# A change to a kernel

A Trainium2 kernel in raw Bass for eight cores. Each change is traced through the code before it is run; then its result is given, and at the end why.

## The inputs

From the reference program:

~~~python
D_MODEL = 1024
BATCH = 1
SEQ = 512
DEPTH = 2
N_HEADS = 16
D_NOPE = 64
D_V = 64
D_CQ = 256
D_CKV = 128
IDX_HEADS = 8
IDX_DIM = 64
TOPK_MAX = 256
Q_BLOCK = 128
W_IN_COLS = D_CQ + D_CKV + IDX_DIM + IDX_HEADS
CONV_WIDTH = 31
D_FF = 4 * D_MODEL
NUM_BUCKETS = 32
MAX_EXACT = 16
MAX_DISTANCE = 128
EPS = 1e-6
N_ATTN_LAYERS = (DEPTH + 1) // 2
N_CONV_LAYERS = DEPTH // 2
kernel_name = "dsa_conformer_interleaved_hybrid"
_drawn_inputs = setup_inputs
def setup_inputs(seed: int = 0) -> dict:
    key = jax.random.key(seed)
    ks = iter(jax.random.split(key, 32))
    nrm = lambda shape, scale: jax.random.normal(next(ks), shape, jnp.float32) * scale
    gain = lambda shape: 1.0 + 0.05 * jax.random.normal(next(ks), shape, jnp.float32)
    nA, nB, D = N_ATTN_LAYERS, N_CONV_LAYERS, D_MODEL
    return {
        "x": nrm((BATCH, SEQ, D), 1.0),
        "norm_mix": gain((DEPTH, D)),
        "norm_mlp": gain((DEPTH, D)),
        "norm_final": gain((D,)),
        "rel_bias": nrm((NUM_BUCKETS, N_HEADS), 0.5),
        "attn_w_in": nrm((nA, D, W_IN_COLS), D ** -0.5),
        "attn_q_norm": gain((nA, D_CQ)),
        "attn_kv_norm": gain((nA, D_CKV)),
        "attn_kidx_norm": gain((nA, IDX_DIM)),
        "attn_w_qidx": nrm((nA, D_CQ, IDX_HEADS * IDX_DIM), D_CQ ** -0.5),
        "attn_w_uq": nrm((nA, D_CQ, N_HEADS * D_NOPE), D_CQ ** -0.5),
        "attn_w_uk": nrm((nA, D_CKV, N_HEADS, D_NOPE), D_CKV ** -0.5),
        "attn_w_uv": nrm((nA, D_CKV, N_HEADS, D_V), D_CKV ** -0.5),
        "attn_w_o": nrm((nA, N_HEADS * D_V, D), (N_HEADS * D_V) ** -0.5),
        "conv_w_pw1": nrm((nB, D, 2 * D), D ** -0.5),
        "conv_b_pw1": nrm((nB, 2 * D), 0.02),
        "conv_w_dw": nrm((nB, CONV_WIDTH, D), CONV_WIDTH ** -0.5),
        "conv_b_dw": nrm((nB, D), 0.02),
        "conv_ln_g": gain((nB, D)),
        "conv_ln_b": nrm((nB, D), 0.02),
        "conv_w_pw2": nrm((nB, D, D), D ** -0.5),
        "conv_b_pw2": nrm((nB, D), 0.02),
        "mlp_w_up": nrm((DEPTH, D, D_FF), D ** -0.5),
        "mlp_w_down": nrm((DEPTH, D_FF, D), D_FF ** -0.5),
    }
def setup_inputs(seed=0):
    import zlib
    import numpy as np
    out = dict(_drawn_inputs(seed))
    spreads = {}
    factors = {'attn_kv_norm': 3.133,
     'conv_b_pw1': 6.557,
     'conv_b_dw': 3.889,
     'conv_ln_b': 7.811,
     'conv_b_pw2': 4.455,
     'conv_ln_g': 3.833}
    for name, (base, spread) in spreads.items():
        noise = np.random.default_rng([zlib.crc32(name.encode()), seed]).standard_normal(out[name].shape)
        drawn = base * np.exp(spread * noise) if base else spread * noise
        out[name] = __import__('jax').numpy.asarray(drawn.astype(out[name].dtype))
    for name, factor in factors.items():
        out[name] = (out[name] * factor).astype(out[name].dtype)
    return out
~~~

## The kernel

This version passes the check below. Parts that the changes do not touch are left out, as marked.

~~~python
from contextlib import ExitStack
import concourse.bass as bass
from concourse import mybir
from concourse.alu_op_type import AluOpType as ALU
F32 = mybir.dt.float32
ACT = mybir.ActivationFunctionType
AXIS = mybir.AxisListType
CORES = 8
P = 128
SEQ, D, D_FF = 512, 1024, 4096
KT = D // P
HEADS, D_HEAD = 16, 64
# ... lines 13 to 19 stand in the diff
EPS = 1e-6
MASKED, NOT_YET, TAKEN = -1e30, -3e38, -3.4e38
OWN = SEQ // CORES
HALO = 32
ROWS = OWN + HALO
KB = SEQ // P
NEAR = SEQ - ROWS - MAX_DISTANCE
BAND = SEQ - NEAR
REV = ROWS - 1 + BAND
X_PARTS = ((0, 1), (1, 2), (2, 4), (4, 6), (6, 7), (7, 8))
X_PART = tuple(i for i, (first, end) in enumerate(X_PARTS) for _ in range(first, end))
# ... lines 31 to 38 left out
RING, EARLY = 18, 10
def mlp_chunk(layer, kind, j):
    first = (C_MLP0, C_MLP1)[layer]
    if kind == "up":
        return first + (4 * j if j < 2 else 8 * j - 8)
    return first + min(8 * j + 12, 8 * GROUPS - 4 * (GROUPS - j))
V_MIX0, V_MLP0, V_MIX1, V_MLP1, V_QN, V_BDW, V_LNG, V_LNB, V_DW = 0, 8, 16, 24, 32, 34, 42, 50, 58
# ... lines 46 to 60 stand in the diff
    with ctx:
        def sb(name, shape, dt=F32):
            return ctx.enter_context(nc.sbuf_tensor(name, shape, dt))
        def sem(name):
            return ctx.enter_context(nc.semaphore(name))
        ring = sb("ring", [P, RING, CHUNK])
        attn_b = sb("attn_b", [P, 4096])
# ... lines 68 to 74 stand in the diff
        ps = ctx.enter_context(nc.psum_tensor("ps", [P, 8, 512], F32))
        def tiles(ap, n):
            return ap.rearrange("p (k n) -> p k n", n=n)
        attn_a = ring[:, EARLY:RING, :].rearrange("p c n -> p (c n)")
        band = tiles(attn_a[0:ROWS, 0:HEADS * BAND], BAND)
# ... lines 80 to 95 stand in the diff
        caus = sc[0:ROWS, 4608:5120]
        rows_rsum = tiles(sc[:, 512:704], ROWS)
        sqk, ssum = tiles(sc[:, 0:1024], SEQ), sc[:, 1024:1536]
        junk = sc[:, 2304:3328]
        relb, onehot, revs = sc[0:NB, 3328:3344], sc[0:NB, 3344:3344 + REV], sc[0:HEADS, 3840:3840 + REV]
# ... lines 101 to 108 left out
        uT, conv, dev, dsq = tiles(sc[:, 4096:4864], ROWS), sc[:, 0:512], sc[:, 512:1024], sc[:, 1024:1536]
        act_taps, tap_sums, products = ([t[:, 512 * i:512 * i + 512].rearrange("p (m j n) -> p m j n", m=2, n=OWN) for i in r]
                                        for t, r in ((attn_b, range(ACT_PLACES)), (attn_b, range(ACT_PLACES, ACT_PLACES + 2)),
                                                     (sa, range(2))))
        z, sz, squares = sc[:, 2560:3072], sc[:, 3072:3584], sc[:, 2560:3584]
# ... lines 114 to 121 stand in the diff
        rsum = tiles(sc[0:ROWS, 704:960], P)
        ms, rr = [small[0:ROWS, 120 + i:121 + i] for i in range(4)], [small[0:ROWS, 124 + i:125 + i] for i in range(4)]
# ... lines 124 to 144 stand in the diff
                "halo_mm", "chain", "glu_mm", "glu_own_rdy", "glu_halo_rdy", "gate_rdy", "u_rdy", "ut_mm", "tap", "mean_mm",
                "dev_rdy", "dsq_rdy", "var_mm", "z_rdy", "silu_rdy", "table_rdy", "act_taps_rdy",
                "conv_rdy", "val_mm", "val_rdy", "inv_rdy", "root_rdy", "ones_rdy", "y_rdy", "nfin_in",
                "batch_summed", "parts_rdy", "pick_rdy", "pick_mm", "rr2_rdy"))
        x_in = [sem(f"x_in{i}") for i in range(len(X_PARTS))]
        ring_in = [sem(f"ring_in{i}") for i in range(RING)]
        def col(v, k=0):
            return vec[:, v + k:v + k + 1]
# ... lines 153 to 165 left out
        def slot_free(sp, c):
            if c >= RING:
                sp.wait_ge(used, c - RING + 1)
            elif c >= EARLY + 6:
                sp.wait_ge(pv_mm, HEADS // 2)
# ... lines 171 to 189 stand in the diff
            sp.dma_start(rev_dram.ap(), revs).then_inc(rev_out, 16)
            sp.wait_ge(rev_out, 16)
            skewed = bass.AP(tensor=rev_dram, offset=0, ap=[[1, ROWS], [REV, HEADS], [1, BAND]])
            sp.dma_start(band[:, :, :], skewed).then_inc(band_in, 16)
            for c in range(CHUNKS):
                slot_free(sp, c)
                sp.dma_start(at(c), weights[c]).then_inc(ring_in[c % RING], 16)
                if c == C_MLP0 + 12:
                    sp.wait_ge(x_rdy, 2)
                    sp.dma_start(bp2, b_pw2).then_inc(bias_in, 16)
                    sp.dma_start(nfin, norm_final.to_broadcast([OWN, D])).then_inc(nfin_in, 16)
            sp.wait_ge(y_rdy, 2)
            sp.dma_start(out, y).then_inc(out_done, 16)
            sp.wait_ge(out_done, 16)
        @block.gpsimd
        def _(pool):
            pool.memset(ident[:, :], 0.0).then_inc(const_rdy, 1)
            pool.memset(ones[:, :], 1.0).then_inc(const_rdy, 1)
            pool.wait_ge(const_rdy, 2)
            pool.affine_select(out=ident[:, :], in_=ident[:, :], compare_op=ALU.not_equal, fill=1.0, base=0,
                               pattern=[[-1, P]], channel_multiplier=1).then_inc(const_rdy, 1)
            for k in range(KT):
                pool.wait_ge(sqk_rdy, k + 1)
                if k == 0:
                    pool.tensor_scalar(ssum, sqk[:, 0, :], 1.0, 1.0, ALU.mult, ALU.mult).then_inc(ssum_add, 1)
# ... lines 215 to 220 stand in the diff
                pool.tensor_tensor(lg[:, h, NEAR:SEQ], lg[:, h, NEAR:SEQ], band[:, h, :], ALU.add).then_inc(bias_added, 1)
        @block.scalar
        def _(act):
            roots = [0]
            def square_root(dst, src):
                roots[0] += 1
                act.wait_ge(inv_rdy, roots[0])
                act.activation(dst, src, ACT.Sqrt).then_inc(root_rdy, 1)
            act.dma_start(gain[:, :], first_gain).then_inc(gain_in, 16)
            act.dma_start(relb, rel_bias).then_inc(rel_in, 16)
            act.dma_start(onehot, buckets).then_inc(rel_in, 16)
            def load_table(function):
                tables[0] += 1
                act.activation(small[:, 231:232], ones[:, 0:1], function).then_inc(table_rdy, 1)
# ... lines 235 to 296 stand in the diff
                    act.activation(lg[:, t, :], lg[:, t, :], ACT.Exp, bias=nmax[:, t:t + 1],
                                   accum_out=sums[:, t:t + 1]).then_inc(ex_rdy, 1)
                h = t - 2
                if h >= 0:
# ... lines 301 to 303 left out
                    act.activation(pT[:, h % 4, :], ps[:, h % 2, 0:KB * ROWS], ACT.Copy).then_inc(pt_rdy, 1)
            def norm_stat(n, rows):
                act.wait_ge(x_rdy, 2 * n + 2)
                act.activation(squares[0:rows, :] if n else junk[0:rows, :], x[0:rows, :], ACT.Square, scale=D ** -0.5,
                               accum_out=ms[n][0:rows, :]).then_inc(ss_rdy, 1)
# ... lines 309 to 354 left out
            def multiply_taps(g, number):
# ... lines 356 to 358 left out
                for m in range(2):
                    for j in range(BATCH):
                        i = BATCH * number + j
                        last = act.activation(act_taps[batch % ACT_PLACES][:, m, j, :], uT[:, 2 * g + m, i:i + OWN], ACT.Identity,
                                              scale=col(V_DW, TAPS * (2 * g + m) + i), bias=0.0 if i else col(V_BDW, 2 * g + m))
# ... lines 364 to 388 left out
            for half in range(2):
                t = slice(512 * half, 512 * half + 512)
                act.wait_ge(x_rdy, 7 + half)
                act.activation(last_squares[:, half, :], x[0:OWN, t], ACT.Square, scale=D ** -0.5,
                               accum_out=ms3[half]).then_inc(ss_rdy, 1)
            square_root(root10[0:OWN, 0:1], inv10[0:OWN, 0:1])
            act.wait_ge(rr_rdy, 5)
            act.activation(y[:, 512:1024], y[:, 512:1024], ACT.Copy, scale=rr[3][0:OWN, :]).then_inc(y_rdy, 1)
        @block.vector
        def _(dve):
            links = [0]
            def link(ins):
                links[0] += 1
                ins.then_inc(chain, 1)
                dve.wait_ge(chain, links[0])
            roots = [0]
            def inverse_root(dst, v, i, y, t):
                roots[0] += 1
                dve.reciprocal(i, v).then_inc(inv_rdy, 1)
                dve.wait_ge(root_rdy, roots[0])
                link(dve.tensor_tensor(t, y, y, ALU.mult))
                link(dve.tensor_tensor(t, t, v, ALU.mult))
                link(dve.tensor_scalar(t, t, -0.5, 1.5, ALU.mult, ALU.add))
                return dve.tensor_tensor(dst, y, t, ALU.mult)
            def row_inverse_root(dst, mean_square, rows):
# ... lines 414 to 422 stand in the diff
                pick_rdy, 1)
            dve.tensor_copy(tiles(pick[OWN:ROWS, :], HALO),
# ... lines 425 to 470 stand in the diff
                dve.match_replace(score, m8, score, TAKEN).then_inc(taken, 1)
                dve.wait_ge(taken, 2 * r + 2)
            dve.tensor_scalar(score, score, TAKEN, MASKED, ALU.not_equal, ALU.mult).then_inc(mask_rdy, 1)
            dve.wait_ge(mask_rdy, 1)
            dve.tensor_tensor(score, score, caus, ALU.add).then_inc(mask_rdy, 1)
            dve.wait_ge(mask_rdy, 2)
            for t in range(HEADS + 4):
                if t < HEADS:
# ... lines 479 to 482 left out
                    dve.tensor_scalar(nmax[:, t:t + 1], rmax[:, t:t + 1], -1.0, None, ALU.mult).then_inc(nm_rdy, 1)
# ... lines 484 to 558 left out
            def multiply(g, number):
                dst = products[number % 2] if number else tap_sums[g % 2]
                i = VECTOR_BATCHES[number]
                dve.tensor_tensor(dst[:, :, 0:min(BATCH, TAPS - i), :], *windows(g, i), ALU.mult).then_inc(tap, 1)
            def add(g, number, after):
# ... lines 564 to 622 left out
            for half in range(2):
                t = slice(512 * half, 512 * half + 512)
                dve.scalar_tensor_tensor(x[0:OWN, t], own_half(half), rr[2][0:OWN, :], x[0:OWN, t], ALU.mult,
                                         ALU.add).then_inc(x_rdy, 1)
            dve.wait_ge(nfin_in, 16)
            for half in range(2):
                t = slice(512 * half, 512 * half + 512)
                dve.wait_ge(x_rdy, 7 + half)
                last = dve.tensor_tensor(y[:, t], x[0:OWN, t], nfin[:, t], ALU.mult)
# ... lines 632 to 636 left out
            dve.tensor_scalar(y[:, 0:512], y[:, 0:512], rr[3][0:OWN, :], None, ALU.mult).then_inc(y_rdy, 1)
        @block.tensor
        def _(pe):
            def keep_clock(pause, bank):
                for _ in range(PAUSES[pause]):
# ... lines 642 to 678 stand in the diff
                                         stop=k == 1)
# ... lines 680 to 726 stand in the diff
            def values(pair):
                pe.wait_ge(pt_rdy, 2 * pair + 2)
                if pair >= 2:
                    pe.wait_ge(o_rdy, pair - 1)
# ... lines 731 to 737 left out
            def inverse_sums(pair):
# ... lines 739 to 741 left out
                pe.transpose(ps[:, 4 + pair % 2, 0:ROWS], rsum[:, pair % 2, :], ident[0:ROWS, 0:ROWS]).then_inc(ot_mm, 1)
# ... lines 743 to 753 left out
            def out_rows(pair, rows):
                w, first, last = tiles(at(C_WO + pair // 2), D)[:, pair % 2, :], pair == 0, pair == KT - 1
# ... lines 756 to 831 left out
            def mlp(layer):
# ... lines 833 to 853 left out
                def own_side(j, f):
                    first = P * (f % 4) + OWN * (f // 4)
                    return hid_own[j % 2][:, first:first + OWN]
                def halo_side(j, f):
                    first = P * (f % 2) + HALO * (f // 2)
# ... lines 859 to 908 left out
            def by_channel(g):
# ... lines 910 to 913 left out
                dst = values_and_gates(g)
# ... lines 915 to 969 left out
def kernel(**inputs):
# ... lines 971 to 976 left out
    def by_partition(w):
        return _np.ascontiguousarray(w.reshape(-1, P, w.shape[-1]).transpose(1, 0, 2))
# ... lines 979 to 993 left out
    def cols(v):
        return v.reshape(-1, P).T
    w_in = a["attn_w_in"][0]
    c_q, c_kv, k_idx, w_idx = _np.split(w_in, [D_CQ, D_CQ + D_CKV, D_CQ + D_CKV + IDX_DIM], axis=1)
    vectors = [cols(a["norm_mix"][0]), cols(a["norm_mlp"][0]), cols(a["norm_mix"][1]), cols(a["norm_mlp"][1]),
# ... lines 999 to 1002 left out
    near = NB // 2
    large = near + (_np.log(_np.maximum(dist, 1).astype(_np.float32) / near) / _np.float32(_math.log(MAX_DISTANCE / near))
                    * (NB - near)).astype(_np.int32)
    bucket = _np.where(dist < near, dist, _np.minimum(large, NB - 1))
# ... lines 1007 to 1019 stand in the diff
    for core in range(CORES):
        newest = OWN * core + OWN - 1
        keys = _np.zeros((SEQ, D), _np.float32)
        keys[SEQ - 1 - newest:] = xs[:newest + 1]
        own = _np.ascontiguousarray(keys[::-1][:ROWS])
# ... lines 1025 to 1035 stand in the diff
    program(nc, *args)
    r = _run(nc, maps, core_ids=list(range(CORES)))
    return _np.concatenate([r.results[c]["out"][::-1] for c in range(CORES)])[None]
~~~

## The check

Each version is built for the chip and then run in the instruction-level simulator with its race detector on. The run must end, and the outputs must be finite and agree with the reference within bounds. A version can fail by a data race, a semaphore race, a deadlock, NaN or inf, wrong values, a read of memory that it has not written, or a refusal by the build. The simulator fills memory that was never written with NaN and refuses most reads of bytes that still belong to an earlier tile. The race detector takes semaphore waits and drains, with what follows from them, as order. Queue order serves between TensorE's matmuls and transposes, except in the row-tile case below; on another engine it does not order a compute instruction's write after an earlier compute instruction's read, whatever the distance. It also counts as data races, when nothing orders them, two engines on one PSUM bank and 32-partition quadrant, reads included; two matmuls from different row tiles of one tiling mode into one bank and quadrant; and two Pool instructions in which different Q7 cores both read or both write the same 16 partitions, the cores being counted from each operand's start partition. A wait on an engine's compute instruction covers its earlier compute instructions. Most reads of SBUF or PSUM bytes last written under another tensor's name are refused, padding included.

## Change 1, to the kernel above

~~~diff
--- before.py
+++ after.py
@@ -13,7 +13,9 @@
 D_CQ, D_CKV = 256, 128
 IDX_HEADS, IDX_DIM = 8, 64
 W_IN = D_CQ + D_CKV + IDX_DIM + IDX_HEADS
-KV_COLS, OWN_COLS = D_CKV + IDX_DIM, D_CQ + IDX_HEADS
+KW_COLS = IDX_DIM + IDX_HEADS
+Q_COLS = KW_COLS + D_CQ
+G_QN, G_KIN, G_COLS = KT, KT + 2, KT + 3
 TOPK = min(256, SEQ // 4)
 NB, MAX_DISTANCE = 32, 128
 TAPS = 31
@@ -46,15 +48,17 @@
 V_KVN = V_DW + KT * TAPS
 V_KIN, V_PW1 = V_KVN + 1, V_KVN + 2
 V_HALO, V_ALL = V_PW1 + 2 * KT, V_PW1 + 2 * KT + 1
+SCORE_BANKS, LATENT_BANKS = (6, 7, 0, 1), (1, 0, 4, 3)
+VALUE_ORDER = tuple((kb, part) for part in range(2) for kb in range(KB))
 UNITS, BATCH, ACT_BATCHES, ACT_PLACES = 4, 4, 3, 6
 ACT_TAPS = BATCH * ACT_BATCHES
 VECTOR_BATCHES = tuple(range(ACT_TAPS, TAPS, BATCH))
 V_STEPS = 2 * len(VECTOR_BATCHES) - 1
 HALF = KT // 2
-PAUSES = {"first inputs": 8, "projection norms": 9, "key latents": 4, "index queries": 2, "exponentials": 8,
+PAUSES = {"first inputs": 8, "exponentials": 8,
           "first probabilities": 3, "deviations": 5, "gated rows": 14, "second pointwise sums": 8,
           "attention's sums": 6, "first MLP's sums": 4}
-def program(nc, keys_t, own_x, causal, first_gain, vectors, w_in, rel_bias, buckets, w_qidx, w_uq, w_uk, w_uv,
+def program(nc, first_in, own_x, causal, first_gain, vectors, rel_bias, buckets, w_qidx, w_uq, w_uk, w_uv,
             b_pw2, norm_final, weights, out):
     rev_dram = nc.dram_tensor("reversed_bias", (HEADS, REV), F32, kind="Internal")
     ctx = ExitStack()
@@ -68,7 +72,7 @@
         sa = sb("sa", [P, 4096])
         sc = sb("sc", [P, 5120])
         x = sb("x", [ROWS, D])
-        vec, gain = sb("vec", [P, V_ALL]), sb("gain", [P, KT])
+        vec, gain = sb("vec", [P, V_ALL]), sb("gain", [P, G_COLS])
         ident = sb("ident", [P, P])
         ones = sb("ones", [P, P])
         pick, small = sb("pick", [ROWS, P]), sb("small", [P, 240])
@@ -80,16 +84,17 @@
         ckv = tiles(attn_a[:, 3584:4096], P)
         lg = tiles(attn_a[0:ROWS, 4096:4096 + HEADS * SEQ], SEQ)
         val = tiles(attn_a[:, 12288:16384], HEADS * D_HEAD)
-        xkT, win = tiles(attn_a[:, 4096:8192], SEQ), tiles(attn_a[:, 8192:8192 + KT * W_IN], W_IN)
+        xin = tiles(attn_a[:, 4096:4096 + KT * (SEQ + W_IN)], SEQ + W_IN)
+        xkT, win = xin[:, :, 0:SEQ], xin[:, :, SEQ:SEQ + W_IN]
         wqidx, wuq = tiles(attn_a[:, 12288:13312], 512), tiles(attn_a[:, 13312:15360], 1024)
-        xoT = tiles(attn_a[:, 15360:15360 + KT * ROWS], ROWS)
         def own_keys(k):
             last = xkT[:, k, SEQ - 1:SEQ]
             return bass.AP(tensor=last.tensor, offset=last.offset, ap=[last.ap[0], [-1, ROWS]])
         wuk, wuv = tiles(attn_b[:, 0:1024], P), attn_b[:, 1024:2048]
         qlT, ckvT = tiles(attn_b[:, 2048:3584], ROWS), attn_b[:, 3584:4096]
         qiT, qhT, cqT = tiles(sa[:, 0:384], ROWS), tiles(sa[:, 384:1152], ROWS), tiles(sa[:, 1152:1344], ROWS)
-        cq, kid, kidT = sa[0:ROWS, 1344:1600], tiles(sa[:, 1600:2112], P), sa[:, 2112:2624]
+        wT, ksq, kidT = sa[IDX_DIM:KW_COLS, 1344:1344 + ROWS], sa[0:IDX_DIM, 1600:2112], sa[:, 2112:2624]
+        cqsq, rdiag, kvsq = sc[:, 1728:1920], tiles(attn_b[:, 2048:2560], P), tiles(attn_b[:, 2560:3072], P)
         relu_s = tiles(sa[0:ROWS, 2624:3648], SEQ)
         score = sc[0:ROWS, 0:512]
         pT, oT = tiles(sc[:, 1536:3072], KB * ROWS), tiles(sc[:, 3840:4608], ROWS)
@@ -114,8 +119,9 @@
         x3g = tiles(sc[:, 1536:2048], OWN)
         last_squares = tiles(sc[0:OWN, 0:1024], 512)
         y = sc[0:OWN, 3584:4608]
-        v5, ms9, v10, r10 = small[:, 0:5], small[:, 5:14], small[:, 14:24], small[:, 24:34]
-        sso = small[0:ROWS, 34:35]
+        ss5, ms5, v5, r5, y5, t5 = (small[:, 5 * i:5 * i + 5] for i in range(6))
+        ksum, v4, r4, y4, t4 = (small[:, 128 + 4 * i:132 + 4 * i] for i in range(5))
+        exponent, v10 = small[:, 32:37], small[:, 148:149]
         wsc = small[0:ROWS, 40:48]
         m8 = small[0:ROWS, 48:56]
         rmax, nmax, sums = (small[0:ROWS, 56 + 16 * i:72 + 16 * i] for i in range(3))
@@ -124,21 +130,23 @@
         ms3 = [small[0:OWN, 222 + i:223 + i] for i in range(2)]
         mean, rr2, rr_parts = small[:, 128:192], small[:, 232:234], small[0:ROWS, 234:236]
         inv, root, step = (sc[:, 1536 + OWN * i:1536 + OWN * i + OWN] for i in range(3))
-        inv10, root10, step10 = (small[:, 192 + 10 * i:202 + 10 * i] for i in range(3))
+        inv10, root10, step10 = (small[:, 192 + i:193 + i] for i in range(3))
         variance, rstd = sc[:, 1728:1792], sc[:, 4608:4672]
-        (vec_in, gain_in, own_rdy, xo_in, rel_in, caus_in, wq_in, wu_in, rev_out, band_in, bias_in, out_done, const_rdy,
-         win_rdy, sqk_rdy, ssum_add, ss_mm, rev_mm, rev_rdy, kv_mm, own_mm, stat_rdy, own_stat, ckv_rdy,
-         kid_rdy, cq_rdy, kT_mm, kT_rdy, cqT_mm, cqT_rdy, qi_mm, qi_rdy, qh_mm, qh_rdy, sc_mm, sc_relu, sc_acc, taken,
+        (vec_in, gain_in, xo_in, rel_in, caus_in, wq_in, wuq_in, wu_in, rev_out, band_in, bias_in, out_done, const_rdy,
+         win_rdy, ckvw_rdy, sqk_rdy, ssum_add, rev_mm, rev_rdy, cq_mm, kid_mm, kid_rdy, wT_rdy, wsc_mm, wsc_rdy, ksq_rdy, ksum_mm,
+         ksum_rdy, step4, r4_rdy, rdiag_rdy, scale_mm, scaled, cqsq_rdy, cqsum_mm, ckv_mm, stat_rdy, step5, r5_rdy, ckv_rdy,
+         kT_mm, kT_rdy, cqT_rdy, qi_mm, qi_rdy, qh_mm, qh_rdy, sc_mm, sc_relu, sc_acc, taken,
          mask_rdy, ql_mm, ql_rdy, lg_mm, lg_rdy, bias_added, lgd_rdy, nm_rdy, ex_rdy, rc_rdy, pt_mm, pt_rdy, pv_mm,
          o_rdy, ot_mm, rt_rdy, x_rdy, ss_rdy, rr_rdy, used, xt_mm, xg_rdy, relu_rdy, hid_rdy, ht_mm,
          halo_mm, chain, glu_mm, glu_own_rdy, glu_halo_rdy, gate_rdy, u_rdy, ut_mm, tap, mean_mm, dev_rdy, dsq_rdy,
          var_mm, z_rdy, silu_rdy, table_rdy, act_taps_rdy, conv_rdy, val_mm, val_rdy, inv_rdy, root_rdy,
          ones_rdy, y_rdy, nfin_in, batch_summed, parts_rdy, pick_rdy, pick_mm, rr2_rdy) = (
             sem(name) for name in (
-                "vec_in", "gain_in", "own_rdy", "xo_in", "rel_in", "caus_in", "wq_in", "wu_in", "rev_out", "band_in", "bias_in",
-                "out_done", "const_rdy", "win_rdy", "sqk_rdy", "ssum_add", "ss_mm", "rev_mm", "rev_rdy",
-                "kv_mm", "own_mm", "stat_rdy", "own_stat", "ckv_rdy", "kid_rdy", "cq_rdy", "kT_mm", "kT_rdy",
-                "cqT_mm", "cqT_rdy", "qi_mm", "qi_rdy", "qh_mm", "qh_rdy", "sc_mm", "sc_relu", "sc_acc", "taken",
+                "vec_in", "gain_in", "xo_in", "rel_in", "caus_in", "wq_in", "wuq_in", "wu_in", "rev_out", "band_in", "bias_in",
+                "out_done", "const_rdy", "win_rdy", "ckvw_rdy", "sqk_rdy", "ssum_add", "rev_mm", "rev_rdy", "cq_mm", "kid_mm",
+                "kid_rdy", "wT_rdy", "wsc_mm", "wsc_rdy", "ksq_rdy", "ksum_mm", "ksum_rdy", "step4", "r4_rdy", "rdiag_rdy",
+                "scale_mm", "scaled", "cqsq_rdy", "cqsum_mm", "ckv_mm", "stat_rdy", "step5", "r5_rdy", "ckv_rdy",
+                "kT_mm", "kT_rdy", "cqT_rdy", "qi_mm", "qi_rdy", "qh_mm", "qh_rdy", "sc_mm", "sc_relu", "sc_acc", "taken",
                 "mask_rdy", "ql_mm", "ql_rdy", "lg_mm", "lg_rdy", "bias_added", "lgd_rdy", "nm_rdy", "ex_rdy",
                 "rc_rdy", "pt_mm", "pt_rdy", "pv_mm", "o_rdy", "ot_mm", "rt_rdy", "x_rdy", "ss_rdy", "rr_rdy",
                 "used", "xt_mm", "xg_rdy", "relu_rdy", "hid_rdy", "ht_mm",
@@ -171,19 +179,18 @@
             elif c >= EARLY + 2:
                 sp.wait_ge(pt_mm, 4 * (c - EARLY - 1))
             elif c >= EARLY:
-                sp.wait_ge(kT_mm, 2)
+                sp.wait_ge(kT_mm, 1)
                 sp.wait_ge(bias_added, HEADS)
         block = ctx.enter_context(nc.Block())
         @block.sync
         def _(sp):
             for i, (first, end) in enumerate(X_PARTS):
-                sp.dma_start(xkT[:, first:end, :], keys_t[:, first:end, :]).then_inc(x_in[i], 16)
-                sp.dma_start(win[:, first:end, :], w_in[:, first:end, :]).then_inc(x_in[i], 16)
+                sp.dma_start(xin[:, first:end, :], first_in[:, first:end, :]).then_inc(x_in[i], 16)
+            sp.dma_start(wqidx[:, :, :], w_qidx).then_inc(wq_in, 16)
+            sp.dma_start(wuq[:, :, :], w_uq).then_inc(wuq_in, 16)
             sp.dma_start(vec[:, :], vectors).then_inc(vec_in, 16)
+            sp.dma_start(caus, causal).then_inc(caus_in, 16)
             sp.dma_start(x[:, :], own_x).then_inc(xo_in, 16)
-            sp.dma_start(wqidx[:, :, :], w_qidx).then_inc(wq_in, 16)
-            sp.dma_start(wuq[:, :, :], w_uq).then_inc(wu_in, 16)
-            sp.dma_start(caus, causal).then_inc(caus_in, 16)
             sp.dma_start(wuk[:, :, :], w_uk).then_inc(wu_in, 16)
             sp.dma_start(wuv, w_uv).then_inc(wu_in, 16)
             sp.wait_ge(rev_rdy, 1)
@@ -215,6 +222,30 @@
                 else:
                     pool.wait_ge(ssum_add, k)
                     pool.tensor_tensor(ssum, ssum, sqk[:, k % 2, :], ALU.add).then_inc(ssum_add, 1)
+            def inverse_root(dst, v, y, t, steps):
+                def link(ins):
+                    steps[1] += 1
+                    ins.then_inc(steps[0], 1)
+                    pool.wait_ge(steps[0], steps[1])
+                link(pool.tensor_tensor(y, v, exponent[:, 0:v.shape[1]], ALU.pow))
+                link(pool.tensor_tensor(t, y, y, ALU.mult))
+                link(pool.tensor_tensor(t, t, v, ALU.mult))
+                link(pool.tensor_scalar(t, t, -0.5, 1.5, ALU.mult, ALU.add))
+                return pool.tensor_tensor(dst, y, t, ALU.mult)
+            pool.memset(exponent, -0.5).then_inc(step5, 1)
+            pool.wait_ge(step5, 1)
+            pool.wait_ge(ksum_rdy, 2)
+            pool.tensor_scalar(v4, ss5[:, 0:4], EPS, EPS * EPS, ALU.mult, ALU.add).then_inc(step4, 1)
+            pool.wait_ge(step4, 1)
+            pool.tensor_tensor(v4, v4, ksum, ALU.add).then_inc(step4, 1)
+            pool.wait_ge(step4, 2)
+            inverse_root(r4, v4, y4, t4, [step4, 2]).then_inc(r4_rdy, 1)
+            pool.wait_ge(stat_rdy, KB + 2)
+            pool.tensor_scalar(v5, ss5, EPS, EPS * EPS, ALU.mult, ALU.add).then_inc(step5, 1)
+            pool.wait_ge(step5, 2)
+            pool.tensor_tensor(v5, v5, ms5, ALU.add).then_inc(step5, 1)
+            pool.wait_ge(step5, 3)
+            inverse_root(r5, v5, y5, t5, [step5, 3]).then_inc(r5_rdy, 1)
             pool.wait_ge(band_in, 16)
             for h in range(HEADS):
                 pool.wait_ge(lg_rdy, h + 1)
@@ -235,62 +266,81 @@
                 act.wait_ge(table_rdy, tables[0])
             tables = [0]
             act.wait_ge(const_rdy, 2)
-            load_table(ACT.Sqrt)
+            load_table(ACT.Exp)
             for k in range(KT):
-                act.wait_ge(x_in[X_PART[k]], 32)
+                act.wait_ge(x_in[X_PART[k]], 16)
                 if k >= 2:
                     act.wait_ge(ssum_add, k - 1)
                 act.activation(sqk[:, k % 2, :], xkT[:, k, :], ACT.Square, scale=D ** -0.5).then_inc(sqk_rdy, 1)
-                act.activation(xoT[:, k, :], own_keys(k), ACT.Copy).then_inc(own_rdy, 1)
-            act.wait_ge(xo_in, 16)
-            act.activation(junk[0:ROWS, :], x[:, :], ACT.Square, scale=D ** -0.5, accum_out=sso).then_inc(own_stat, 1)
-            for b in range(KB):
-                act.wait_ge(kv_mm, b + 1)
-                act.activation(sa[:, 2624 + 192 * b:2752 + 192 * b], ps[:, b, 0:D_CKV], ACT.Square, scale=D_CKV ** -0.5,
-                               accum_out=ms9[:, b:b + 1]).then_inc(stat_rdy, 1)
-                act.activation(sa[:, 2752 + 192 * b:2816 + 192 * b], ps[:, b, D_CKV:KV_COLS], ACT.Square, scale=IDX_DIM ** -0.5,
-                               accum_out=ms9[:, 4 + b:5 + b]).then_inc(stat_rdy, 1)
-            act.wait_ge(own_mm, 1)
-            act.wait_ge(ones_rdy, 2)
-            act.activation(sc[0:ROWS, 1728:1984], ps[0:ROWS, 4, 0:D_CQ], ACT.Square, scale=D_CQ ** -0.5,
-                           accum_out=ms9[0:ROWS, 8:9]).then_inc(own_stat, 1)
-            square_root(root10, inv10)
-            act.wait_ge(cq_rdy, 2)
-            for b in range(KB):
-                act.activation(ckv[:, b, :], ps[:, b, 0:D_CKV], ACT.Copy, scale=r10[:, b:b + 1]).then_inc(ckv_rdy, 1)
-            act.wait_ge(kT_mm, 1)
-            act.activation(ckvT, ps[:, 6, :], ACT.Copy, scale=col(V_KVN)).then_inc(kT_rdy, 1)
-            act.wait_ge(qi_mm, 1)
-            act.activation(qiT.rearrange("p k n -> p (k n)"), ps[:, 4, 0:4 * ROWS], ACT.Copy).then_inc(qi_rdy, 1)
-            def queries(n):
-                act.wait_ge(qh_mm, n + 1)
-                act.activation(qhT[:, 4 * n:4 * n + 4, :].rearrange("p k n -> p (k n)"), ps[:, 1 + n, 0:4 * ROWS], ACT.Copy,
-                               scale=D_HEAD ** -0.5).then_inc(qh_rdy, 1)
+            act.wait_ge(gain_in, 16)
+            act.wait_ge(cq_mm, 1)
+            for n in range(2):
+                act.activation(cqT[:, n, :], ps[:, 2 + n, 0:ROWS], ACT.Copy, scale=gain[:, G_QN + n:G_QN + n + 1]).then_inc(
+                    cqT_rdy, 1)
+            act.wait_ge(kid_mm, 2)
+            for half in range(2):
+                act.activation(kidT[IDX_DIM * half:IDX_DIM * half + IDX_DIM, 256:512], ps[0:IDX_DIM, 1, 0:256], ACT.Copy).then_inc(
+                    kid_rdy, 1)
+            newest = ps[IDX_DIM:KW_COLS, 1, 255:256]
+            act.activation(wT, bass.AP(tensor=newest.tensor, offset=newest.offset, ap=[newest.ap[0], [-1, ROWS]]), ACT.Copy).then_inc(
+                wT_rdy, 1)
+            act.wait_ge(qi_mm, 2)
+            act.activation(qiT[:, 1:4, :].rearrange("p k n -> p (k n)"), ps[:, 4, 0:3 * ROWS], ACT.Copy,
+                           scale=gain[:, G_KIN:G_KIN + 1]).then_inc(qi_rdy, 1)
+            act.wait_ge(kid_rdy, 4)
+            act.activation(ksq, kidT[0:IDX_DIM, :], ACT.Square, scale=IDX_DIM ** -0.5).then_inc(ksq_rdy, 1)
             for h in range(IDX_HEADS):
                 act.wait_ge(sc_mm, h + 1)
                 if h >= 2:
                     act.wait_ge(sc_acc, h - 1)
-                act.activation(relu_s[:, h % 2, :], ps[0:ROWS, 3 + h % 2, :], ACT.Relu).then_inc(sc_relu, 1)
+                act.activation(relu_s[:, h % 2, :], ps[0:ROWS, SCORE_BANKS[h % 4], :], ACT.Relu).then_inc(sc_relu, 1)
+                if h == 1:
+                    act.wait_ge(ksum_mm, 1)
+                    act.activation(ss5[:, 0:4], ps[:, 2, 208:212], ACT.Copy).then_inc(ksum_rdy, 1)
+                    act.activation(ksum, ps[:, 2, 212:216], ACT.Copy).then_inc(ksum_rdy, 1)
+                if h == 4:
+                    act.wait_ge(r4_rdy, 1)
+                    for b in range(KB):
+                        act.activation(rdiag[:, b, :], ident[:, :], ACT.Copy, scale=r4[:, b:b + 1]).then_inc(rdiag_rdy, 1)
+            act.activation(tiles(cqsq, ROWS), ps[:, 2:4, 0:ROWS], ACT.Square, scale=D_CQ ** -0.5).then_inc(cqsq_rdy, 1)
+            act.wait_ge(ones_rdy, 2)
+            act.wait_ge(xo_in, 16)
+            act.activation(junk[0:ROWS, :], x[:, :], ACT.Square, scale=D ** -0.5, accum_out=ss5[0:ROWS, 4:5]).then_inc(stat_rdy, 1)
+            act.wait_ge(cqsum_mm, 1)
+            act.activation(ms5[0:ROWS, 4:5], ps[0:ROWS, 2, 216:217], ACT.Copy).then_inc(stat_rdy, 1)
+            act.wait_ge(ckv_mm, 1)
+            for b in range(KB):
+                act.activation(kvsq[:, b, :], ps[:, 5, P * b:P * b + P], ACT.Square, scale=D_CKV ** -0.5,
+                               accum_out=ms5[:, b:b + 1]).then_inc(stat_rdy, 1)
+            def queries(n):
+                act.wait_ge(qh_mm, n + 1)
+                act.activation(qhT[:, 4 * n:4 * n + 4, :].rearrange("p k n -> p (k n)"), ps[:, 4 - n, 0:4 * ROWS], ACT.Copy,
+                               scale=D_HEAD ** -0.5).then_inc(qh_rdy, 1)
             queries(0)
             queries(1)
-            def take_values(*parts):
-                for n in parts:
-                    act.wait_ge(val_mm, n + 1)
-                    act.activation(val[:, n // 2, 512 * (n % 2):512 * (n % 2) + 512], ps[:, 3 - n % 2, :],
-                                   ACT.Copy).then_inc(val_rdy, 1)
-            take_values(0, 1)
             latents = qlT.rearrange("p (g m e) n -> p g e m n", m=4, e=2)
+            act.wait_ge(r5_rdy, 1)
+            for b in range(KB):
+                act.activation(ckv[:, b, :], ps[:, 5, P * b:P * b + P], ACT.Copy, scale=r5[:, b:b + 1]).then_inc(ckv_rdy, 1)
             for n in range(4):
                 act.wait_ge(ql_mm, n + 1)
-                act.activation(latents[:, n % 2, n // 2], tiles(ps[:, (1, 4, 5, 0)[n], 0:4 * ROWS], ROWS),
+                act.activation(latents[:, n % 2, n // 2], tiles(ps[:, LATENT_BANKS[n], 0:4 * ROWS], ROWS),
                                ACT.Copy).then_inc(ql_rdy, 1)
-            take_values(2, 3)
-            load_table(ACT.Exp)
+            act.wait_ge(kT_mm, 1)
+            act.wait_ge(vec_in, 16)
+            act.activation(ckvT, ps[:, 7, :], ACT.Copy, scale=col(V_KVN)).then_inc(kT_rdy, 1)
+            def take_values(first):
+                for i in range(first, first + KB):
+                    kb, part = VALUE_ORDER[i]
+                    act.wait_ge(val_mm, i + 1)
+                    act.activation(val[:, kb, 512 * part:512 * part + 512], ps[:, 2 + i % 2, :], ACT.Copy).then_inc(val_rdy, 1)
             for h in range(HEADS):
+                if h == HEADS // 2:
+                    take_values(0)
                 if h == HEADS - 4:
-                    take_values(*range(4, 2 * KB))
+                    take_values(KB)
                 act.wait_ge(lg_mm, h + 1)
-                act.activation(lg[:, h, :], ps[0:ROWS, 6 + h % 2, :], ACT.Copy).then_inc(lg_rdy, 1)
+                act.activation(lg[:, h, :], ps[0:ROWS, 6 + h % 2, :], ACT.Copy, scale=r5[0:ROWS, 4:5]).then_inc(lg_rdy, 1)
             for t in range(HEADS + 2):
                 if t < HEADS:
                     act.wait_ge(nm_rdy, t + 1)
@@ -414,9 +464,8 @@
                 v = v10[0:rows, 0:1]
                 link(dve.tensor_scalar(v, mean_square, EPS, None, ALU.add))
                 return inverse_root(dst, v, inv10[0:rows, 0:1], root10[0:rows, 0:1], step10[0:rows, 0:1])
-            dve.memset(v10[:, 9:10], 1.0).then_inc(ones_rdy, 1)
-            dve.memset(ms9[:, 8:9], 1.0).then_inc(ones_rdy, 1)
-            dve.memset(v5[:, 4:5], 1.0).then_inc(ones_rdy, 1)
+            dve.memset(ss5[:, 4:5], 1.0).then_inc(ones_rdy, 1)
+            dve.memset(ms5[:, 4:5], 1.0).then_inc(ones_rdy, 1)
             dve.memset(rr_parts, 0.0).then_inc(parts_rdy, 1)
             dve.wait_ge(const_rdy, 3)
             dve.tensor_copy(tiles(pick[0:OWN, :], OWN), ident[0:OWN, 0:OWN].unsqueeze(1).to_broadcast([OWN, 2, OWN])).then_inc(
@@ -425,46 +474,35 @@
                             ident[OWN:ROWS, OWN:ROWS].unsqueeze(1).to_broadcast([HALO, 4, HALO])).then_inc(pick_rdy, 1)
             dve.wait_ge(gain_in, 16)
             for k in range(KT):
-                dve.wait_ge(x_in[X_PART[k]], 32)
-                dve.tensor_scalar(win[:, k, :], win[:, k, :], gain[:, k:k + 1], None, ALU.mult).then_inc(win_rdy, 1)
-            dve.wait_ge(own_stat, 1)
-            dve.wait_ge(ones_rdy, 3)
-            dve.tensor_scalar(v10[0:ROWS, 9:10], sso, EPS, None, ALU.add)
-            dve.tensor_scalar(v5[0:ROWS, 4:5], sso, EPS, None, ALU.add)
-            dve.wait_ge(ss_mm, 1)
-            link(dve.tensor_scalar(v5[:, 0:4], ps[:, 5, 0:4], EPS, None, ALU.add))
-            dve.wait_ge(stat_rdy, 2 * KB)
-            dve.wait_ge(own_stat, 2)
-            for t, v in ((slice(0, 4), slice(0, 4)), (slice(4, 9), slice(0, 5))):
-                last = dve.scalar_tensor_tensor(v10[:, t], v5[:, v], EPS, ms9[:, t], ALU.mult, ALU.add)
-            link(last)
-            link(inverse_root(r10, v10, inv10, root10, step10))
-            own_scaled = [dve.tensor_scalar(cq, ps[0:ROWS, 4, 0:D_CQ], r10[0:ROWS, 8:9], None, ALU.mult),
-                          dve.tensor_scalar(wsc, ps[0:ROWS, 4, D_CQ:OWN_COLS], r10[0:ROWS, 9:10], (IDX_HEADS * IDX_DIM) ** -0.5,
-                                            ALU.mult, ALU.mult)]
-            for ins in own_scaled:
-                ins.then_inc(cq_rdy, 1)
-            dve.wait_ge(rev_mm, 1)
-            dve.tensor_copy(revs, ps[0:HEADS, 7, 0:REV]).then_inc(rev_rdy, 1)
-            dve.wait_ge(cqT_mm, 1)
-            for n in range(2):
-                dve.tensor_scalar(cqT[:, n, :], ps[:, 5, 128 * n:128 * n + ROWS], col(V_QN, n), None, ALU.mult).then_inc(
-                    cqT_rdy, 1)
-            for b in range(KB):
-                dve.wait_ge(ckv_rdy, b + 1)
-                dve.tensor_scalar(tiles(kid[:, b, :], IDX_DIM), ps[:, b, D_CKV:KV_COLS].unsqueeze(1).to_broadcast([P, 2, IDX_DIM]),
-                                  r10[:, 4 + b:5 + b], None, ALU.mult).then_inc(kid_rdy, 1)
-            dve.wait_ge(kT_mm, 2)
-            dve.tensor_scalar(kidT, ps[:, 7, :], col(V_KIN), None, ALU.mult).then_inc(kT_rdy, 1)
-            dve.wait_ge(caus_in, 16)
-            dve.wait_ge(cq_rdy, 2)
+                dve.wait_ge(x_in[X_PART[k]], 16)
+                for part, done in ((slice(0, Q_COLS), win_rdy), (slice(Q_COLS, W_IN), ckvw_rdy)):
+                    dve.tensor_scalar(win[:, k, part], win[:, k, part], gain[:, k:k + 1], None, ALU.mult).then_inc(done, 1)
+                if k == 1:
+                    dve.wait_ge(rev_mm, 1)
+                    dve.tensor_copy(revs, ps[0:HEADS, 7, 0:REV]).then_inc(rev_rdy, 1)
+            dve.wait_ge(kid_mm, 1)
+            for half in range(2):
+                dve.tensor_copy(kidT[IDX_DIM * half:IDX_DIM * half + IDX_DIM, 0:256], ps[0:IDX_DIM, 0, 0:256]).then_inc(kid_rdy, 1)
+            dve.wait_ge(qi_mm, 1)
+            dve.tensor_scalar(qiT[:, 0, :], ps[:, 5, 0:ROWS], gain[:, G_KIN:G_KIN + 1], None, ALU.mult).then_inc(qi_rdy, 1)
+            dve.wait_ge(wsc_mm, 1)
+            dve.tensor_scalar(wsc, ps[0:ROWS, 2, 200:208], (IDX_HEADS * IDX_DIM) ** -0.5, None, ALU.mult).then_inc(wsc_rdy, 1)
+            dve.wait_ge(wsc_rdy, 1)
             for h in range(IDX_HEADS):
                 dve.wait_ge(sc_relu, h + 1)
-                if h:
+                if h == 0:
+                    ins = dve.tensor_scalar(score, relu_s[:, 0, :], wsc[:, 0:1], None, ALU.mult)
+                else:
                     dve.wait_ge(sc_acc, h)
-                dve.scalar_tensor_tensor(score, relu_s[:, h % 2, :], wsc[:, h:h + 1], score if h else caus, ALU.mult,
-                                         ALU.add).then_inc(sc_acc, 1)
+                    ins = dve.scalar_tensor_tensor(score, relu_s[:, h % 2, :], wsc[:, h:h + 1], score, ALU.mult, ALU.add)
+                ins.then_inc(sc_acc, 1)
+            dve.wait_ge(scale_mm, 1)
             dve.wait_ge(sc_acc, IDX_HEADS)
+            dve.tensor_tensor(score, score, ps[0:ROWS, 6, :], ALU.mult).then_inc(scaled, 1)
+            dve.wait_ge(caus_in, 16)
+            dve.wait_ge(scaled, 1)
+            dve.tensor_tensor(score, score, caus, ALU.add).then_inc(scaled, 1)
+            dve.wait_ge(scaled, 2)
             for r in range(TOPK // 8):
                 dve.max(m8, score).then_inc(taken, 1)
                 dve.wait_ge(taken, 2 * r + 1)
@@ -642,37 +680,26 @@
                     pe.matmul(ps[:, bank, 0:P], ones[:, :], ones[:, :], start=True, stop=True)
             pe.wait_ge(const_rdy, 3)
             keep_clock("first inputs", 6)
-            for k in range(KT + 1):
-                if k < KT:
-                    pe.wait_ge(win_rdy, k + 1)
-                    for b in range(KB):
-                        last = pe.matmul(ps[:, b, 0:KV_COLS], xkT[:, k, P * b:P * b + P], win[:, k, 0:KV_COLS], start=k == 0,
-                                         stop=k == KT - 1)
-                        if k == KT - 1:
-                            last.then_inc(kv_mm, 1)
-                if k:
-                    pe.wait_ge(own_rdy, k)
-                    last = pe.matmul(ps[0:ROWS, 4, 0:OWN_COLS], xoT[:, k - 1, :], win[:, k - 1, KV_COLS:W_IN], start=k == 1,
-                                     stop=k == KT)
-            last.then_inc(own_mm, 1)
-            pe.wait_ge(rel_in, 32)
-            pe.matmul(ps[0:HEADS, 7, 0:REV], relb, onehot, start=True, stop=True).then_inc(rev_mm, 1)
-            pe.wait_ge(ssum_add, KT)
-            for b in range(KB):
-                last = pe.matmul(ps[:, 5, b:b + 1], ssum[:, P * b:P * b + P], ones[:, 0:1], start=True, stop=True)
-            last.then_inc(ss_mm, 1)
-            keep_clock("projection norms", 6)
-            pe.wait_ge(cq_rdy, 2)
-            for n in range(2):
-                last = pe.transpose(ps[:, 5, 128 * n:128 * n + ROWS], cq[:, 128 * n:128 * n + 128], ident[0:ROWS, 0:ROWS])
-            last.then_inc(cqT_mm, 1)
-            keep_clock("key latents", 6)
-            pe.wait_ge(ckv_rdy, KB)
-            for b in range(KB):
-                last = pe.transpose(ps[:, 6, P * b:P * b + P], ckv[:, b, :], ident[:, :])
-            last.then_inc(kT_mm, 1)
-            def feature_tiles(bank, w, first):
-                for t in range(4):
+            def latent_keys(b, k):
+                return pe.matmul(ps[:, 5, P * b:P * b + P], xkT[:, k, P * b:P * b + P], win[:, k, Q_COLS:W_IN], start=k == 0,
+                                 stop=k == KT - 1)
+            for k in range(KT):
+                pe.wait_ge(win_rdy, k + 1)
+                for n in range(2):
+                    last = pe.matmul(ps[:, 2 + n, 0:ROWS], win[:, k, KW_COLS + P * n:KW_COLS + P * n + P],
+                                     own_keys(k), start=k == 0, stop=k == KT - 1)
+                if k == KT - 1:
+                    last.then_inc(cq_mm, 1)
+                for half in range(2):
+                    last = pe.matmul(ps[0:KW_COLS, half, 0:256], win[:, k, 0:KW_COLS], xkT[:, k, 256 * half:256 * half + 256],
+                                     start=k == 0, stop=k == KT - 1)
+                    if k == KT - 1:
+                        last.then_inc(kid_mm, 1)
+                if k == 0:
+                    pe.wait_ge(rel_in, 32)
+                    pe.matmul(ps[0:HEADS, 7, 0:REV], relb, onehot, start=True, stop=True).then_inc(rev_mm, 1)
+            def feature_tiles(bank, w, first, n):
+                for t in range(n):
                     f = slice(P * (first + t), P * (first + t) + P)
                     for k in range(2):
                         last = pe.matmul(ps[:, bank, ROWS * t:ROWS * t + ROWS], w[:, k, f], cqT[:, k, :], start=k == 0,
@@ -680,47 +707,75 @@
                 return last
             pe.wait_ge(wq_in, 16)
             pe.wait_ge(cqT_rdy, 2)
-            feature_tiles(4, wqidx, 0).then_inc(qi_mm, 1)
+            feature_tiles(5, wqidx, 0, 1).then_inc(qi_mm, 1)
+            feature_tiles(4, wqidx, 1, 3).then_inc(qi_mm, 1)
+            pe.wait_ge(wT_rdy, 1)
+            pe.transpose(ps[0:ROWS, 2, 200:208], wT, ident[IDX_DIM:KW_COLS, IDX_DIM:KW_COLS]).then_inc(wsc_mm, 1)
+            pe.wait_ge(kid_rdy, 4)
+            for h in range(IDX_HEADS):
+                half = slice(IDX_DIM * (h % 2), IDX_DIM * (h % 2) + IDX_DIM)
+                if h in (0, 2):
+                    pe.wait_ge(qi_rdy, 1 + h // 2)
+                if h >= 4:
+                    pe.wait_ge(sc_relu, h - 3)
+                pe.matmul(ps[0:ROWS, SCORE_BANKS[h % 4], :], qiT[half, h // 2, :], kidT[half, :], start=True, stop=True).then_inc(
+                    sc_mm, 1)
+                if h == 3:
+                    pe.wait_ge(ksq_rdy, 1)
+                    pe.wait_ge(ssum_add, KT)
+                    pe.wait_ge(wsc_rdy, 1)
+                    for b in range(KB):
+                        pe.matmul(ps[:, 2, 208 + b:209 + b], ssum[:, P * b:P * b + P], ones[:, 0:1], start=True, stop=True)
+                        last = pe.matmul(ps[:, 2, 212 + b:213 + b], ksq[:, P * b:P * b + P], ones[0:IDX_DIM, 0:1], start=True,
+                                         stop=True)
+                    last.then_inc(ksum_mm, 1)
+            pe.wait_ge(ckvw_rdy, KT)
             pe.wait_ge(rev_rdy, 1)
-            pe.wait_ge(kid_rdy, KB)
             for b in range(KB):
-                last = pe.transpose(ps[:, 7, P * b:P * b + P], kid[:, b, :], ident[:, :])
-            last.then_inc(kT_mm, 1)
-            pe.wait_ge(qi_rdy, 1)
-            keep_clock("index queries", 0)
-            pe.wait_ge(kT_rdy, 2)
-            for h in range(IDX_HEADS):
-                half = slice(64 * (h % 2), 64 * (h % 2) + 64)
-                if h >= 2:
-                    pe.wait_ge(sc_relu, h - 1)
-                pe.matmul(ps[0:ROWS, 3 + h % 2, :], qiT[half, h // 2, :], kidT[half, :], start=True, stop=True).then_inc(
-                    sc_mm, 1)
-            pe.wait_ge(wu_in, 48)
-            feature_tiles(1, wuq, 0).then_inc(qh_mm, 1)
-            feature_tiles(2, wuq, 4).then_inc(qh_mm, 1)
-            def key_values(*parts):
-                for n in parts:
-                    if n == 0:
-                        pe.wait_ge(sc_relu, IDX_HEADS)
-                    elif n == 1:
-                        pe.wait_ge(qh_rdy, 2)
-                    else:
-                        pe.wait_ge(val_rdy, n - 1)
-                    pe.matmul(ps[:, 3 - n % 2, :], ckvT[:, P * (n // 2):P * (n // 2) + P],
-                              wuv[:, 512 * (n % 2):512 * (n % 2) + 512], start=True, stop=True).then_inc(val_mm, 1)
-            key_values(0, 1)
+                for k in range(KT):
+                    last = latent_keys(b, k)
+                if b == 0:
+                    pe.wait_ge(sc_relu, 5)
+                    for part in range(KB):
+                        pe.wait_ge(rdiag_rdy, part + 1)
+                        r = pe.matmul(ps[0:ROWS, 6, P * part:P * part + P], ones[:, 0:ROWS], rdiag[:, part, :], start=True, stop=True)
+                    r.then_inc(scale_mm, 1)
+            last.then_inc(ckv_mm, 1)
+            pe.wait_ge(cqsq_rdy, 1)
+            for n in range(2):
+                last = pe.matmul(ps[0:ROWS, 2, 216:217], cqsq[:, ROWS * n:ROWS * n + ROWS], ones[:, 0:1], start=n == 0, stop=n == 1)
+            last.then_inc(cqsum_mm, 1)
+            pe.wait_ge(wuq_in, 16)
+            feature_tiles(4, wuq, 0, 4).then_inc(qh_mm, 1)
+            pe.wait_ge(sc_relu, IDX_HEADS)
+            feature_tiles(3, wuq, 4, 4).then_inc(qh_mm, 1)
+            pe.wait_ge(wu_in, 32)
             pe.wait_ge(qh_rdy, 2)
             for n in range(4):
                 half = slice(64 * (n // 2), 64 * (n // 2) + 64)
                 for t in range(4):
-                    last = pe.matmul(ps[:, (1, 4, 5, 0)[n], ROWS * t:ROWS * t + ROWS], wuk[half, 4 * (n % 2) + t, :],
+                    last = pe.matmul(ps[:, LATENT_BANKS[n], ROWS * t:ROWS * t + ROWS], wuk[half, 4 * (n % 2) + t, :],
                                      qhT[half, 4 * (n % 2) + t, :], start=True, stop=True)
                 last.then_inc(ql_mm, 1)
-            key_values(2, 3)
+            pe.wait_ge(ckv_rdy, KB)
+            for b in range(KB):
+                last = pe.transpose(ps[:, 7, P * b:P * b + P], ckv[:, b, :], ident[:, :])
+            last.then_inc(kT_mm, 1)
+            def key_values(first):
+                for i in range(first, first + KB):
+                    kb, part = VALUE_ORDER[i]
+                    if i >= 2:
+                        pe.wait_ge(val_rdy, i - 1)
+                    pe.matmul(ps[:, 2 + i % 2, :], ckvT[:, P * kb:P * kb + P], wuv[:, 512 * part:512 * part + 512], start=True,
+                              stop=True).then_inc(val_mm, 1)
+            pe.wait_ge(kT_rdy, 1)
             pe.wait_ge(ql_rdy, 4)
+            pe.wait_ge(scaled, 1)
             for h in range(HEADS):
+                if h == HEADS // 2:
+                    key_values(0)
                 if h == HEADS - 4:
-                    key_values(*range(4, 2 * KB))
+                    key_values(KB)
                 if h >= 2:
                     pe.wait_ge(lg_rdy, h - 1)
                 pe.matmul(ps[0:ROWS, 6 + h % 2, :], qlT[:, h, :], ckvT, start=True, stop=True).then_inc(lg_mm, 1)
@@ -1007,13 +1062,14 @@
     buckets = (bucket[None, :] == _np.arange(NB)[:, None]).astype(_np.float32)
     buckets[NB - 1] -= 1.0
     shared = {
-        "first_gain": cols(a["norm_mix"][0]).copy(),
-        "w_in": by_partition(_np.concatenate([c_kv, k_idx, c_q, w_idx], axis=1)),
+        "first_gain": _np.ascontiguousarray(_np.concatenate(
+            [cols(a["norm_mix"][0]), cols(a["attn_q_norm"][0]), _np.concatenate([a["attn_kidx_norm"][0]] * 2)[:, None]], axis=1)),
         "rel_bias": _np.ascontiguousarray(a["rel_bias"]), "buckets": buckets,
         "w_qidx": by_partition(a["attn_w_qidx"][0]), "w_uq": by_partition(a["attn_w_uq"][0]),
         "w_uk": by_partition(a["attn_w_uk"][0].transpose(1, 2, 0).reshape(HEADS * D_HEAD, D_CKV)),
         "w_uv": _np.ascontiguousarray(a["attn_w_uv"][0].reshape(D_CKV, HEADS * D_HEAD)),
         "b_pw2": _np.ascontiguousarray(a["conv_b_pw2"]), "norm_final": a["norm_final"].reshape(1, D), "weights": weights}
+    first_weights = by_partition(_np.concatenate([k_idx, w_idx, c_q, c_kv], axis=1))
     xs = a["x"][0]
     rows, slots = _np.arange(ROWS), _np.arange(SEQ)
     maps = []
@@ -1025,11 +1081,11 @@
         token = newest - SEQ + 1 + slots
         visible = (slots[None, :] <= SEQ - 1 - rows[:, None]) & (token[None, :] >= 0)
         halo = _np.full((P, 1), 1.0 if core else 0.0, _np.float32)
-        maps.append({"keys_t": by_partition(keys.T), "own_x": own,
+        maps.append({"first_in": _np.ascontiguousarray(_np.concatenate([by_partition(keys.T), first_weights], axis=2)), "own_x": own,
                      "causal": _np.where(visible, 0.0, NOT_YET).astype(_np.float32),
                      "vectors": _np.ascontiguousarray(_np.concatenate(vectors + [halo], axis=1)), **shared})
     nc = _bacc.Bacc("TRN2", target_bir_lowering=False, num_devices=1)
-    names = ("keys_t", "own_x", "causal", "first_gain", "vectors", "w_in", "rel_bias", "buckets", "w_qidx", "w_uq",
+    names = ("first_in", "own_x", "causal", "first_gain", "vectors", "rel_bias", "buckets", "w_qidx", "w_uq",
              "w_uk", "w_uv", "b_pw2", "norm_final", "weights")
     args = [nc.dram_tensor(n, maps[0][n].shape, _mybir.dt.float32, kind="ExternalInput").ap() for n in names]
     args.append(nc.dram_tensor("out", (OWN, D), _mybir.dt.float32, kind="ExternalOutput").ap())
~~~

### Trace

1. The hunks in order.
 - Constants: W_IN = 456, KW_COLS = 72, Q_COLS = 328, G_COLS = 11.
 - SCORE_BANKS and LATENT_BANKS are added; three pauses go.
 - `gain` widens from 8 to 11 columns.
 - `xin` joins keys and weights; `xoT`, `cq` and `kid` go; `wT`, `ksq`, `cqsq`, `rdiag` and `kvsq` come.
 - `small` columns and the semaphore list are recast; slot waits use kT_mm 1.
 - SP issues one DMA per input part.
 - Pool gains two inverse roots by `ALU.pow`.
 - ACT, DVE and PE attention prologues are rewritten; ss_mm and the DVE wait on it are removed.
 - The host concatenates inputs.

2. Space of the views. `xin` spans 4096 to 4096 + 8*968 = 11840, below `wqidx` at 12288. `gain` grows 12 bytes per partition. In `sa`: cqT ends 1344, wT ends 1440, ksq is 1600 to 2112, kidT to 2624, relu_s to 3648, all disjoint. The host order is k_idx, w_idx, c_q, c_kv, so columns 0:72, 72:328 and 328:456 match the slices.

3. Input counts. `x_in[X_PART[k]]` now takes one 16 per part, and both readers wait for 16. Column 10 of `gain` holds k_idx norm twice, 128 rows. This agrees.

4. PSUM in the first loop. cq goes to banks 2 and 3, kid to 0 and 1, the reversed bias to 7. ACT reads 2 and 3 after cq_mm 1, DVE bank 0 after kid_mm 1, ACT bank 1 after kid_mm 2. Do scores then hit a bank still being read? h=0 uses bank 6, with keep_clock earlier on the same queue. h=1 uses bank 7, whose DVE read precedes DVE's kid_rdy increments. h=2 uses bank 0 behind `pe.wait_ge(kid_rdy, 4)`; h=3 uses bank 1 behind `pe.wait_ge(wT_rdy, 1)`. h=4 to 7 wait sc_relu 1 to 4, the reads of the same banks.

5. Bank 2 small columns. The transpose to 200:208 follows wT_rdy, issued after ACT read bank 2 to write cqT. The sums at 208:216 wait `wsc_rdy`, so DVE's read is over. ACT's cqsq read is followed by `pe.wait_ge(cqsq_rdy, 1)` before column 216. Each `start` clears bits over the bank, not data, as the Trainium skill's PSUM page states, and no open group shares it. The wT transpose uses partitions 64:72 for both operands.

6. Row tiles. Odd heads start at partition 64 and even ones at 0, but successive ones use banks 6, 7, 0, 1. Reuse at h+4 has the same parity. The ksq matmul with 64 rows and the ssum one with 128 share bank 2, but they are not row tiles of one tiling mode.

7. Removed blocks and their waits. The old DVE stream had `dve.wait_ge(ss_mm, 1)`, and PE raised ss_mm only after `pe.wait_ge(ssum_add, KT)`. That ordered every Pool sum before later DVE work. What needs this order? `sqk` is `tiles(sc[:, 0:1024], SEQ)`, so slot 0 is sc columns 0:512 on 128 partitions. `score` is `sc[0:ROWS, 0:512]`. They are the same bytes on partitions 0 to 95.

8. The Pool reads, by hand. k=0 reads slot 0 and raises ssum_add to 1; k=1 reads slot 1, raising it to 2; k=5 reads slot 1, to 6. k=6 executes `pool.tensor_tensor(ssum, ssum, sqk[:, k % 2, :], ALU.add)` on slot 0, raising it to 7. k=7 reads slot 1, to 8. The last reader of slot 0 is therefore complete only at ssum_add 7.

9. The first score write. At h=0 DVE runs `tensor_scalar(score, relu_s[:, 0, :], wsc[:, 0:1], ...)` after `sc_relu` 1 and `wsc_rdy` 1. Question: does any chain into this contain ssum_add of at least 7?
 - ACT, before its first relu: `act.wait_ge(ssum_add, k - 1)` reaches 6 at k=7, covering Pool operations 0 to 5 only. Its later waits are gain_in, cq_mm, kid_mm, qi_mm, kid_rdy and sc_mm.
 - PE, before sc_mm 1: const_rdy 3, win_rdy, rel_in, wq_in, cqT_rdy, wT_rdy, kid_rdy, qi_rdy.
 - DVE: const_rdy 3, gain_in, x_in, rev_mm, kid_mm, qi_mm, wsc_mm, wsc_rdy, sc_relu.
 Pool's only contributions are const_rdy, from before its sums, and ssum_add 6.

10. Does the new KT wait close it? `pe.wait_ge(ssum_add, KT)` stands in `if h == 3`, after the matmul of h=3. Its result, ksum_mm, is awaited by ACT inside `if h == 1`, after relu 1 has already raised sc_relu to 2. DVE therefore inherits it only with sc_relu 3, at h=2. The writes of h=0 and h=1 have no such edge. Pool k=6 reads sc[:, 0:512] while DVE h=0 writes rows 0:96 of it: an unordered read and write on two engines.

11. Could timing conceal it? Pool's k=6 sum probably ends before the first relu in real time, so values may well be right. The check however counts order through semaphores, and no path exists here.

12. Slot 1 and ssum. Columns 512:1024 and 1024:1536 are not touched by score. `junk` is at 2304 and cqsq at 1728. Only slot 0 is exposed.

13. Pool roots. step4 runs 1, 2, then links to 3 to 6; step5 runs 1 for the exponent, 2, 3, then links to 4 to 7. Each has one issuer and exact waits. `ss5` column 4 below row 96 is memset and covered by ACT's `ones_rdy` 2 before stat_rdy. Whether Pool takes `pow` in tensor_tensor the Trainium skill does not say; no printed line refuses it.

14. Latents and logits. rdiag and kvsq share attn_b with qlT. The scale matmuls on the PE queue precede ql_mm, and ACT wrote and read kvsq earlier, with r5_rdy waiting on stat_rdy KB + 2 = 6 before qlT is written. Bank 6 is read by DVE at `scaled` 1, and PE waits for that before the logits. Bank 5 is rewritten for latent keys after qi was read, since h=0 waited qi_rdy 1. These hold.

15. Ranking. The unordered pair of steps 8 to 10 exists on every schedule and is met at the first score accumulation, ahead of the uncertain `pow` question in effect and certainty. The forecast is a data race on sc columns 0:512 between Pool's seventh sum and DVE's first score write.

Verdict before the run: it fails with a data race (chance of passing: 6 in 100).

### Result

The version failed with a semaphore race.

~~~text
SemaphoreRace: Activation (I-360) increments semaphore 144:qi_rdy from 1 to 2 and is not ordered after PE (I-1323)'s wait for it >= 1, which can be met by DVE (I-817) (incremented it to 1) and also by this update: on hardware the wait may pass after either.
~~~

## Trying a fix

ACT (I-360) raises `qi_rdy` from 1 to 2 after copying `qiT` tiles 1 to 3; DVE (I-817) raises it to 1 after tile 0. PE (I-1323), the h=0 wait, needs tile 0, hence DVE's count. ACT waits `qi_mm` 2 and DVE `qi_mm` 1, and nothing orders ACT's increment after DVE's or after PE's wait, so ACT's could come first. The change's split of one ACT copy set this off. Each writer needs its own semaphore; waiting for 2 at h=0 would lose the early start. `kid_rdy` has two writers too, but every wait takes its full 4. Steps 8 to 10 show a second fault: removing `ss_mm` left the first `score` write unordered against Pool's k=6 read. DVE needs `ssum_add` KT there.

~~~diff
--- before.py
+++ after.py
@@ -156,4 +156,5 @@
                 "batch_summed", "parts_rdy", "pick_rdy", "pick_mm", "rr2_rdy"))
         x_in = [sem(f"x_in{i}") for i in range(len(X_PARTS))]
+        qi_rest_rdy = sem("qi_rest_rdy")
         ring_in = [sem(f"ring_in{i}") for i in range(RING)]
         def col(v, k=0):
@@ -287,5 +288,5 @@
             act.wait_ge(qi_mm, 2)
             act.activation(qiT[:, 1:4, :].rearrange("p k n -> p (k n)"), ps[:, 4, 0:3 * ROWS], ACT.Copy,
-                           scale=gain[:, G_KIN:G_KIN + 1]).then_inc(qi_rdy, 1)
+                           scale=gain[:, G_KIN:G_KIN + 1]).then_inc(qi_rest_rdy, 1)
             act.wait_ge(kid_rdy, 4)
             act.activation(ksq, kidT[0:IDX_DIM, :], ACT.Square, scale=IDX_DIM ** -0.5).then_inc(ksq_rdy, 1)
@@ -489,4 +490,5 @@
             dve.tensor_scalar(wsc, ps[0:ROWS, 2, 200:208], (IDX_HEADS * IDX_DIM) ** -0.5, None, ALU.mult).then_inc(wsc_rdy, 1)
             dve.wait_ge(wsc_rdy, 1)
+            dve.wait_ge(ssum_add, KT)
             for h in range(IDX_HEADS):
                 dve.wait_ge(sc_relu, h + 1)
@@ -716,5 +718,5 @@
                 half = slice(IDX_DIM * (h % 2), IDX_DIM * (h % 2) + IDX_DIM)
                 if h in (0, 2):
-                    pe.wait_ge(qi_rdy, 1 + h // 2)
+                    pe.wait_ge(qi_rdy if h == 0 else qi_rest_rdy, 1)
                 if h >= 4:
                     pe.wait_ge(sc_relu, h - 3)
~~~

Each query semaphore now has one writer and one increment: h=0 takes DVE's, h=2 takes ACT's, and both precede the rewrites of banks 5 and 4. The wait for `ssum_add` 8 puts all Pool reads before `score`; Pool's sums need only ACT's squares, so no cycle arises. One more semaphore brings the printed ones to 131, numbered from about 100, within 256. Pool's `ALU.pow` and left-out lines remain the main risk. Chance of passing: 80 in 100.

The patched version passed the check.

The pass confirms both additions together, in the simulator and not on a chip; neither was tried alone. The fault is cured and the early h = 0 start kept. "Each writer needs its own semaphore" is too strong: ACT waiting for DVE's count before its increment would also do. Slot 0 is free at `ssum_add` 7, so "DVE needs `ssum_add` KT there" asks one count more than the order requires: the eighth sum reads slot 1, which `score` does not touch.

## Why change 1 failed

The deciding rule is that a wait for at least a count races with an increment that it did not count, when the wait can be met also by that increment and it is ordered neither after the wait nor after the increments counted. Before the change one ACT copy wrote the whole of `qiT` and was the only incrementer of its semaphore, so a wait for 1 had one meaning.

The second fault's rule is that a write on one engine needs a path of waits from another engine's earlier read of the same bytes. Before the change the DVE wait on `ss_mm` supplied it.

A chip could be harmed by the first fault (not run). Engines run in parallel and synchronize only through semaphores, as the Trainium skill's architecture page states. If ACT is first, `kid_rdy` 4 covers DVE's work only up to its copies to `kidT`, and the matmuls of h = 0 and h = 1 may read `qiT[:, 0, :]` before it is written.

The trace in hindsight. Step 9 listed `qi_rdy` among PE's waits without asking who raises it. Step 14 went further, closing bank 5 "since h=0 waited qi_rdy 1", which assumes that count is DVE's. In the failing version bank 5 is safe by the wait for 2 at h = 2. Step 14 also says that ACT read `kvsq`; the printed code only writes it, which leaves that step's order unchanged.

The second fault named, in steps 8 to 10, holds by the code, though the run did not report it. The patched version does not have it: `dve.wait_ge(ssum_add, KT)` stands before the score loop.

Step 15 forecast the wrong report, since it did not have the semaphore race among its candidates. ACT's `qi_rdy` increment precedes its first relu on the same queue, and DVE's h = 0 write waits `sc_relu` 1. The semaphore race is therefore met before that write. The `pow` doubt of step 13 is answered for the check by the patched version, which keeps `ALU.pow` and passed.

To carry over. When a change splits one producer's work between two engines but keeps one semaphore, list every incrementer and check that each wait below the total can be met only by the increment it means. Rank two ordering faults by which access or increment the program order reaches first.
